# A change to a kernel

A Trainium2 kernel in Tile. Each change is traced through the code before it is run; then its result is given, and at the end why.

## The inputs

From the reference program:

~~~python
D_MODEL = 1024
BATCH = 1
SEQ = 256
DEPTH = 1
POOL_WINDOWS = (2, 4, 8, 16)
POOL_GROUPS = len(POOL_WINDOWS)
POOL_WIDTH = D_MODEL // 2
POOL_GROUP_DIM = POOL_WIDTH // POOL_GROUPS
ATTN_HEADS = 8
HEAD_DIM = 64
ATTN_WIDTH = ATTN_HEADS * HEAD_DIM
MOBA_BLOCK = 256
MOBA_TOPK = 3
MOBA_Q_CHUNK = 64
ROPE_THETA = 500000.0
ROT_DIM = HEAD_DIM // 4
N_BRANCHES = 2
IN_PROJ_WIDTH = POOL_WIDTH + 3 * ATTN_WIDTH + N_BRANCHES * D_MODEL
PEER_HEADS = 8
PEER_NKEYS = 128
PEER_EXPERTS = PEER_NKEYS * PEER_NKEYS
PEER_QDIM = 256
PEER_HALF = PEER_QDIM // 2
PEER_TOPK = 16
PEER_TOKEN_CHUNK = 128
EPS = 1e-6
NEG = -1e30
kernel_name = "hybrid_pool_moba_peer_adaln"
_drawn_inputs = setup_inputs
def setup_inputs(seed: int = 0) -> dict:
    key = jax.random.key(seed)
    ks = jax.random.split(key, 20)
    D = D_MODEL
    nrm = lambda k, shape, s: jax.random.normal(k, shape, jnp.float32) * s
    return {
        "x": nrm(ks[0], (BATCH, SEQ, D), 1.0),
        "c": nrm(ks[1], (BATCH, D), 1.0),
        "w_ada": nrm(ks[2], (DEPTH, D, 6 * D), 0.5 * D ** -0.5),
        "b_ada": nrm(ks[3], (DEPTH, 6 * D), 0.01),
        "norm_mix_g": 1.0 + nrm(ks[4], (DEPTH, D), 0.02),
        "w_in": nrm(ks[5], (DEPTH, D, IN_PROJ_WIDTH), D ** -0.5),
        "pool_w": nrm(ks[6], (DEPTH, POOL_GROUPS, POOL_GROUP_DIM, POOL_GROUP_DIM), POOL_GROUP_DIM ** -0.5),
        "pool_scale": 1.0 + nrm(ks[7], (DEPTH, POOL_WIDTH), 0.1),
        "w_branch_pool": nrm(ks[8], (DEPTH, POOL_WIDTH, D), POOL_WIDTH ** -0.5),
        "w_branch_attn": nrm(ks[9], (DEPTH, ATTN_WIDTH, D), ATTN_WIDTH ** -0.5),
        "w_out": nrm(ks[10], (DEPTH, D, D), D ** -0.5),
        "norm_ffn_g": 1.0 + nrm(ks[11], (DEPTH, D), 0.02),
        "peer_wq": nrm(ks[12], (DEPTH, D, PEER_HEADS * PEER_QDIM), D ** -0.5),
        "peer_sub_keys": nrm(ks[13], (DEPTH, PEER_HEADS, 2, PEER_NKEYS, PEER_HALF), PEER_HALF ** -0.5),
        "peer_u": nrm(ks[14], (DEPTH, PEER_EXPERTS, D), D ** -0.5),
        "peer_v": nrm(ks[15], (DEPTH, PEER_EXPERTS, D), 0.5),
        "norm_final_g": 1.0 + nrm(ks[16], (D,), 0.02),
    }
def setup_inputs(seed=0):
    import zlib
    import numpy as np
    out = dict(_drawn_inputs(seed))
    spreads = {}
    factors = {'b_ada': 4.771,
     'norm_mix_g': 8.0,
     'pool_scale': 3.198,
     'norm_ffn_g': 25.676,
     'norm_final_g': 8.698}
    for name, (base, spread) in spreads.items():
        noise = np.random.default_rng([zlib.crc32(name.encode()), seed]).standard_normal(out[name].shape)
        drawn = base * np.exp(spread * noise) if base else spread * noise
        out[name] = __import__('jax').numpy.asarray(drawn.astype(out[name].dtype))
    for name, factor in factors.items():
        out[name] = (out[name] * factor).astype(out[name].dtype)
    return out
~~~

## The kernel

This version passes the check below.

~~~python
from contextlib import ExitStack
import concourse.bass as bass
import concourse.tile as tile
from concourse import mybir
from concourse.masks import make_identity
from concourse._compat import with_exitstack
F32 = mybir.dt.float32
F32R = mybir.dt.float32r
BF16 = mybir.dt.bfloat16
I32 = mybir.dt.int32
U32 = mybir.dt.uint32
AF = mybir.ActivationFunctionType
ALU = mybir.AluOpType
AX = mybir.AxisListType
PSUM = bass.MemoryType.PSUM
P = 128
T = 256
D = 1024
KD = D // P
H = 8
DH = 64
NK = 128
TOPK = 16
WINDOWS = (2, 4, 8, 16)
EPS = 1e-6
LOWEST = -3.4028234663852886e38
CAND = [TOPK // (a + 1) for a in range(TOPK)]
NCAND = sum(CAND)
HALF = NK // 2
IW = 4
RAW = 7
END = 2
@with_exitstack
def layer_kernel(ctx: ExitStack, tc: tile.TileContext, A):
    nc = tc.nc
    V, S, G, PE = nc.vector, nc.scalar, nc.gpsimd, nc.tensor
    hid_stack = ExitStack()
    hid = hid_stack.enter_context(tc.tile_pool(name="hid", bufs=1, side="right", reuse_waits="tile"))
    const = ctx.enter_context(tc.tile_pool(name="const", bufs=1))
    keep = ctx.enter_context(tc.tile_pool(name="keep", bufs=1))
    stream = ctx.enter_context(tc.tile_pool(name="stream", bufs=2))
    serial = [0]
    def uid(s):
        serial[0] += 1
        return f"{s}_{serial[0]}"
    def load(src):
        t = stream.tile([P, 1024], F32, tag="raw", name=uid("raw"), bufs=RAW)
        nc.sync.dma_start(t, src)
        return t
    def split(t):
        hi = stream.tile([P, 1024], F32R, tag="whi", name=uid("whi"), bufs=2)
        lo = stream.tile([P, 1024], F32R, tag="wlo", name=uid("wlo"), bufs=2)
        split_into(hi, lo, t)
        return hi, lo
    def split_into(hi, lo, t):
        S.activation(hi, t, AF.Copy)
        V.tensor_tensor(lo, t, hi.bitcast(F32), op=ALU.subtract)
    def run(*gens):
        for g in gens:
            for _ in g:
                pass
    class Side:
        def __init__(self, gen):
            self.gen, self.credit, self.done = gen, 0.0, False
        def add(self, amount):
            self.credit += amount
            while self.credit > 0 and not self.done:
                try:
                    self.credit -= next(self.gen)
                except StopIteration:
                    self.done = True
        def flush(self):
            run(self.gen)
            self.done = True
    ident = const.tile([P, P], F32, name="ident")
    make_identity(nc, ident)
    ones = const.tile([P, P], F32, name="ones")
    V.memset(ones, 1.0)
    eps = const.tile([P, 1], F32, name="eps")
    V.memset(eps, EPS)
    pre_stack = ExitStack()
    pre = pre_stack.enter_context(tc.tile_pool(name="pre", bufs=1, reuse_waits="tile"))
    def const_load(name, key, shape, pool=pre):
        t = pool.tile(shape, F32, name=name)
        nc.sync.dma_start(t, A[key])
        return t
    c_act = keep.tile([P, D], F32, name="c_act")
    nc.sync.dma_start(c_act, A["c"])
    b_col = const_load("b_col", "b_col", [P, 48], keep)
    g_mix = const_load("g_mix", "g_mix", [P, KD])
    g_ffn = const_load("g_ffn", "g_ffn", [P, KD])
    g_out = const_load("g_out", "g_out", [P, KD], keep)
    xT = keep.tile([P, KD, T], F32, name="xT")
    sig = load(A["c"])
    S.activation(sig, sig, AF.Sigmoid)
    V.tensor_tensor(c_act, sig, c_act, op=ALU.mult)
    def mod_block(w, out):
        V.scalar_tensor_tensor(w, w, 1.0, c_act, op0=ALU.mult, op1=ALU.mult, accum_out=out)
    b_scale1 = pre.tile([P, KD], F32, name="b_scale1")
    V.tensor_scalar(b_scale1, b_col[:, KD : 2 * KD], 1.0, None, op0=ALU.add)
    def rstd_of(ss, pool, name):
        v = pool.tile([P, T], F32, tag="rs", name=uid(name), bufs=4)
        V.tensor_scalar(v, ss, 1.0 / D, EPS, op0=ALU.mult, op1=ALU.add)
        r = pool.tile([P, T], F32, tag="rs", name=uid(name), bufs=4)
        S.activation(r, ss, AF.Sqrt, bias=eps, scale=1.0 / D)
        V.reciprocal(r, r)
        q = pool.tile([P, T], F32, tag="rs", name=uid(name), bufs=4)
        V.tensor_tensor(q, r, r, op=ALU.mult)
        V.tensor_tensor(q, q, v, op=ALU.mult)
        V.tensor_scalar(q, q, -0.5, 1.5, op0=ALU.mult, op1=ALU.add)
        out = pool.tile([P, T], F32, tag="rs", name=uid(name), bufs=4)
        V.tensor_tensor(out, r, q, op=ALU.mult)
        return out
    h1 = hid.tile([P, KD, 2, T], F32R, name="h1")
    mix_stack = ExitStack()
    mix = mix_stack.enter_context(tc.tile_pool(name="mix", bufs=1, reuse_waits="tile"))
    with ExitStack() as st:
        first = st.enter_context(tc.tile_pool(name="first", bufs=1, side="right", reuse_waits="tile"))
        ps_in = st.enter_context(tc.tile_pool(name="ps_in", bufs=6, space=PSUM, reuse_waits="tile"))
        ps_t = st.enter_context(tc.tile_pool(name="ps_t", bufs=2, space=PSUM, reuse_waits="tile"))
        acc_in = [[ps_in.tile([P, 512], F32, tag="in", name=f"in{cc}{tt}") for tt in range(2)] for cc in range(3)]
        xn = first.tile([P, KD, T], F32, name="xn")
        mods = first.tile([P, 2, KD], F32, name="mods")
        dots = first.tile([P, 2, KD], F32, name="dots")
        V.memset(dots, 0.0)
        vw = None
        for k in range(KD):
            for sec in range(2):
                mod_block(load(A["w_mod"][sec, k]), dots[:, sec, k : k + 1])
            if k == 0:
                sq = first.tile([P, KD, T], F32, name="sq")
                ss = ps_t.tile([P, 512], F32, tag="t", name="ss1")
                for half in range(2):
                    ks = slice(4 * half, 4 * half + 4)
                    nc.sync.dma_start(xT[:, ks, :], A["x"][half])
                    S.activation(sq[:, ks, :], xT[:, ks, :], AF.Square)
                    for kk in range(4 * half, 4 * half + 4):
                        PE.matmul(ss[:, :T], ones, sq[:, kk, :], start=(kk == 0), stop=(kk == KD - 1))
                r1 = rstd_of(ss[:, :T], first, "rs1")
                for kk in range(KD):
                    V.tensor_tensor(xn[:, kk, :], xT[:, kk, :], r1, op=ALU.mult)
            V.tensor_tensor(mods[:, 0, k : k + 1], dots[:, 0, k : k + 1], b_col[:, k : k + 1], op=ALU.add)
            V.scalar_tensor_tensor(
                mods[:, 1, k : k + 1], dots[:, 1, k : k + 1], b_scale1[:, k : k + 1], g_mix[:, k : k + 1],
                op0=ALU.add, op1=ALU.mult,
            )
            f = first.tile([P, T], F32, tag="hf", name=f"h1f{k}", bufs=2)
            V.tensor_scalar(
                f, xn[:, k, :], mods[:, 1, k : k + 1], mods[:, 0, k : k + 1], op0=ALU.mult, op1=ALU.add
            )
            split_into(h1[:, k, 0, :], h1[:, k, 1, :], f)
            qkw = split(load(A["w_qk"][k]))
            if k % 2 == 0:
                vw = split(load(A["w_v"][k // 2]))
            for cc in range(3):
                hi, lo = qkw if cc < 2 else vw
                sl = slice(cc * 512, (cc + 1) * 512) if cc < 2 else slice((k % 2) * 512, (k % 2 + 1) * 512)
                for tt in range(2):
                    tl = slice(tt * P, (tt + 1) * P)
                    o = acc_in[cc][tt]
                    PE.matmul(o, h1[:, k, 0, tl], hi[:, sl], start=(k == 0), stop=False)
                    PE.matmul(o, h1[:, k, 0, tl], lo[:, sl], start=False, stop=False)
                    PE.matmul(o, h1[:, k, 1, tl], hi[:, sl], start=False, stop=(k == KD - 1))
        rope = [const_load(f"rope{tt}", f"rope{tt}", [P, 2, 8], mix) for tt in range(2)]
        qk = [mix.tile([P, 2, H, DH], F32, name=f"qk{tt}") for tt in range(2)]
        v_sb = [mix.tile([P, 512], F32, name=f"v{tt}") for tt in range(2)]
        for cc in range(2):
            for tt in range(2):
                o = qk[tt][:, cc]
                p3 = acc_in[cc][tt].rearrange("p (h d) -> p h d", h=H)
                S.activation(o, p3, AF.Copy)
                r = mix.tile([P, 4, H, 8], F32, tag="rope", name=f"rp{cc}{tt}", bufs=2)
                x12 = mix.tile([P, H, 16], F32, tag="x12", name=f"x12{cc}{tt}", bufs=2)
                V.tensor_copy(x12, o[:, :, 0:16])
                x1, x2 = x12[:, :, 0:8], x12[:, :, 8:16]
                cos = rope[tt][:, None, 0, :].to_broadcast([P, H, 8])
                sin = rope[tt][:, None, 1, :].to_broadcast([P, H, 8])
                V.tensor_tensor(r[:, 0], x1, cos, op=ALU.mult)
                V.tensor_tensor(r[:, 1], x2, sin, op=ALU.mult)
                V.tensor_tensor(r[:, 2], x1, sin, op=ALU.mult)
                V.tensor_tensor(r[:, 3], x2, cos, op=ALU.mult)
                V.tensor_tensor(o[:, :, 0:8], r[:, 0], r[:, 1], op=ALU.subtract)
                V.tensor_tensor(o[:, :, 8:16], r[:, 2], r[:, 3], op=ALU.add)
        for tt in range(2):
            S.activation(v_sb[tt], acc_in[2][tt], AF.Copy)
    post_stack = ExitStack()
    post = post_stack.enter_context(tc.tile_pool(name="post", bufs=1, side="right", reuse_waits="tile"))
    ps_stack = ExitStack()
    psum = ps_stack.enter_context(tc.tile_pool(name="psum", bufs=8, space=PSUM, reuse_waits="tile"))
    def bank(name):
        return psum.tile([P, 512], F32, tag="p", name=uid(name))
    def product(o, hi, lo, hT, ks, off=0, n=T):
        last = len(ks) - 1
        for j, k in enumerate(ks):
            sl = slice((off + j) * P, (off + j + 1) * P)
            PE.matmul(o, hi[:, sl], hT[:, k, 0, 0:n], start=(j == 0), stop=False)
            PE.matmul(o, hi[:, sl], hT[:, k, 1, 0:n], start=False, stop=False)
            PE.matmul(o, lo[:, sl], hT[:, k, 0, 0:n], start=False, stop=(j == last))
    mod_cols = {}
    def mod_section(sec):
        out = keep.tile([P, KD], F32, name=f"col{sec}")
        V.memset(out, 0.0)
        for k in range(KD):
            mod_block(load(A["w_mod"][sec, k]), out[:, k : k + 1])
            yield 1
        V.tensor_tensor(out, out, b_col[:, sec * KD : (sec + 1) * KD], op=ALU.add)
        mod_cols[sec] = out
    def mod_sections():
        yield from mod_section(2)
        yield from mod_section(4)
        yield from mod_section(3)
    mods_side = Side(mod_sections())
    u_sb = [mix.tile([P, 512], F32, name=f"u{tt}") for tt in range(2)]
    ps_u = [bank(f"u{tt}") for tt in range(2)]
    for k2 in range(4):
        hi, lo = split(load(A["w_u"][k2]))
        for kk in range(2):
            k = 2 * k2 + kk
            sl = slice(kk * 512, (kk + 1) * 512)
            for tt in range(2):
                tl = slice(tt * P, (tt + 1) * P)
                PE.matmul(ps_u[tt], h1[:, k, 0, tl], hi[:, sl], start=(k == 0), stop=False)
                PE.matmul(ps_u[tt], h1[:, k, 0, tl], lo[:, sl], start=False, stop=False)
                PE.matmul(ps_u[tt], h1[:, k, 1, tl], hi[:, sl], start=False, stop=(k == KD - 1))
    for tt in range(2):
        S.activation(u_sb[tt], ps_u[tt], AF.Copy)
    mask = const_load("mask", "mask", [P, T], mix)
    band = [const_load(f"band{s}", f"band{s}", [P, 4, T - s * P], mix) for s in range(2)]
    pool_w = const_load("pool_w", "pool_w", [P, 4, P], mix)
    pool_scale = const_load("pool_scale", "pool_scale", [P, 4], mix)
    att = post.tile([P, 4, 2, T], F32R, name="att")
    pooled = post.tile([P, 4, 2, T], F32R, name="pooled")
    def attention():
        qkT = [mix.tile([P, 4, T], F32, name=f"qkT{s}") for s in range(2)]
        for pr in range(4):
            for s in range(2):
                ps = bank(f"qkT{s}{pr}")
                for tt in range(2):
                    PE.transpose(
                        ps[:, tt * P : (tt + 1) * P],
                        qk[tt][:, s, 2 * pr : 2 * pr + 2, :].rearrange("p h d -> p (h d)"),
                        ident,
                    )
                S.activation(qkT[s][:, pr, :], ps[:, :T], AF.Copy)
                yield 1
        prob = [mix.tile([P, H, (tt + 1) * P], F32, name=f"prob{tt}") for tt in range(2)]
        nmxs = []
        for qt in (1, 0):
            n = (qt + 1) * P
            for p2 in range(2):
                for j in range(2):
                    ps = bank(f"sc{qt}{p2}{j}")
                    rows = slice(j * DH, (j + 1) * DH)
                    for q in range(2):
                        PE.matmul(
                            ps[:, q * n : (q + 1) * n],
                            qkT[0][rows, 2 * p2 + q, qt * P : (qt + 1) * P],
                            qkT[1][rows, 2 * p2 + q, 0:n],
                            start=True,
                            stop=True,
                        )
                    V.tensor_tensor(
                        prob[qt][:, 4 * p2 + j : 4 * p2 + 4 : 2, :],
                        ps[:, 0 : 2 * n].rearrange("p (q n) -> p q n", q=2),
                        mask[:, None, T - n :].to_broadcast([P, 2, n]),
                        op=ALU.add,
                    )
                    yield 1
            mx = mix.tile([P, H], F32, tag="mx", name=f"mx{qt}", bufs=2)
            V.tensor_reduce(mx, prob[qt], axis=AX.X, op=ALU.max)
            nmx = mix.tile([P, H], F32, tag="nmx", name=f"nmx{qt}", bufs=2)
            V.tensor_scalar(nmx, mx, -(DH**-0.5), None, op0=ALU.mult)
            nmxs.append(nmx)
            yield 1
        for qt, nmx in zip((1, 0), nmxs):
            n = (qt + 1) * P
            zs = mix.tile([P, H], F32, tag="zs", name=f"zs{qt}", bufs=2)
            for h in range(H):
                S.activation(
                    prob[qt][:, h, :], prob[qt][:, h, :], AF.Exp,
                    bias=nmx[:, h : h + 1], scale=DH**-0.5, accum_out=zs[:, h : h + 1],
                )
            rz = mix.tile([P, H], F32, tag="rz", name=f"rz{qt}", bufs=2)
            V.reciprocal(rz, zs)
            V.tensor_tensor(prob[qt], prob[qt], rz[:, :, None].to_broadcast([P, H, n]), op=ALU.mult)
            yield 1
        for pr in range(4):
            po = bank(f"pv{pr}")
            for j in range(2):
                h = 2 * pr + j
                ps = bank(f"pT{h}")
                PE.transpose(ps[:, 0:P], prob[0][:, h, :], ident)
                PE.transpose(ps[:, P : 2 * P], prob[1][:, h, 0:P], ident)
                PE.transpose(ps[:, 2 * P : 3 * P], prob[1][:, h, P : 2 * P], ident)
                pT = mix.tile([P, 3 * P], F32, tag="pT", name=f"pTs{h}", bufs=2)
                S.activation(pT, ps[:, : 3 * P], AF.Copy)
                rows = slice(j * DH, (j + 1) * DH)
                cols = slice(h * DH, (h + 1) * DH)
                yield 1
                PE.matmul(po[rows, 0:T], v_sb[0][:, cols], pT[:, 0:T], start=True, stop=False)
                PE.matmul(po[rows, P:T], v_sb[1][:, cols], pT[:, T:], start=False, stop=True)
            split_into(att[:, pr, 0, :], att[:, pr, 1, :], po[:, :T])
            yield 1
    def pooling():
        for g in range(4):
            cols = slice(g * P, (g + 1) * P)
            ps = bank(f"diff{g}")
            PE.matmul(ps[:, 0:T], u_sb[0][:, cols], band[0][:, g, :], start=True, stop=False)
            PE.matmul(ps[:, P:T], u_sb[1][:, cols], band[1][:, g, :], start=False, stop=True)
            diff = mix.tile([P, T], F32, tag="diff", name=f"diffs{g}", bufs=2)
            S.activation(diff, ps[:, :T], AF.Copy)
            yield 1
            ps2 = bank(f"mix{g}")
            PE.matmul(ps2[:, 0:T], pool_w[:, g, :], diff, start=True, stop=True)
            mixed = mix.tile([P, T], F32, tag="mixed", name=f"mixed{g}", bufs=2)
            V.tensor_scalar(mixed, ps2[:, :T], pool_scale[:, g : g + 1], None, op0=ALU.mult)
            split_into(pooled[:, g, 0, :], pooled[:, g, 1, :], mixed)
            yield 1
    def mixers():
        yield from attention()
        yield from pooling()
    zero = pre.tile([P, 512], F32, name="zero")
    V.memset(zero, 0.0)
    def clear():
        for tt in range(2):
            for q in range(8):
                nc.sync.dma_start(
                    A["wt"][tt][:, 16 * q : 16 * q + 16, :].rearrange("j (a b) t -> j a (b t)", a=4),
                    zero[:, None, :].to_broadcast([P, 4, 512]),
                )
                yield 1
    clear_side = Side(clear())
    side = Side(mixers())
    gate = post.tile([P, 16, T], F32, name="gate")
    for m in range(16):
        hi, lo = split(load(A["w_gate"][m]))
        ps = bank(f"gate{m}")
        product(ps[:, :T], hi, lo, h1, range(KD))
        S.activation(gate[:, m, :], ps[:, :T], AF.Sigmoid)
        side.add(3)
        mods_side.add(1)
        clear_side.add(0.25)
    side.flush()
    mix_stack.close()
    merged = post.tile([P, KD, 2, T], F32R, name="merged")
    for m in range(KD):
        hi, lo = split(load(A["w_branch"][m]))
        parts = []
        for b, src in enumerate((pooled, att)):
            ps = bank(f"br{m}_{b}")
            product(ps[:, :T], hi, lo, src, range(4), off=4 * b)
            t = post.tile([P, T], F32, tag="br", name=f"br{m}{b}s", bufs=4)
            V.tensor_tensor(t, ps[:, :T], gate[:, 8 * b + m, :], op=ALU.mult)
            parts.append(t)
        V.tensor_tensor(parts[0], parts[0], parts[1], op=ALU.add)
        split_into(merged[:, m, 0, :], merged[:, m, 1, :], parts[0])
        mods_side.add(1)
    warm = post.tile([P, 1], F32, name="warm")
    S.activation(warm, eps, AF.Sqrt)
    ss2 = bank("ss2")
    for m in range(KD):
        hi, lo = split(load(A["w_out"][m]))
        ps = bank(f"out{m}")
        product(ps[:, :T], hi, lo, merged, range(KD))
        V.scalar_tensor_tensor(
            xT[:, m, :], ps[:, :T], mod_cols[2][:, m : m + 1], xT[:, m, :], op0=ALU.mult, op1=ALU.add
        )
        sq = post.tile([P, T], F32, tag="sq2", name=f"sq2{m}", bufs=2)
        S.activation(sq, xT[:, m, :], AF.Square)
        PE.matmul(ss2[:, :T], ones, sq, start=(m == 0), stop=(m == KD - 1))
        mods_side.add(2)
    mods_side.flush()
    h2 = h1
    gs2 = post.tile([P, KD], F32, name="gs2")
    V.scalar_tensor_tensor(gs2, mod_cols[4], 1.0, g_ffn, op0=ALU.add, op1=ALU.mult)
    r2 = rstd_of(ss2[:, :T], post, "rs2")
    for k in range(KD):
        y = post.tile([P, T], F32, tag="h2y", name=f"h2y{k}", bufs=2)
        V.tensor_tensor(y, xT[:, k, :], r2, op=ALU.mult)
        f = post.tile([P, T], F32, tag="h2f", name=f"h2f{k}", bufs=2)
        sc, bi = gs2[:, k : k + 1], mod_cols[3][:, k : k + 1]
        S.activation(f, y, AF.Identity, bias=bi, scale=sc)
        S.activation(h2[:, k, 0, :], f, AF.Copy)
        V.tensor_tensor(h2[:, k, 1, :], f, h2[:, k, 0, :].bitcast(F32), op=ALU.subtract)
    post_stack.close()
    pre_stack.close()
    big = ctx.enter_context(tc.tile_pool(name="big", bufs=1, reuse_waits="tile"))
    act = big.tile([P, NK, T], F32, name="act")
    tail = act[:, HALF:, :].rearrange("p i t -> p (i t)")
    used = [0]
    def scratch(*shape, dtype=F32):
        n = 1
        for d in shape:
            n *= d
        t = tail[:, used[0] : used[0] + n]
        used[0] += n
        assert used[0] <= (NK - HALF) * T
        if dtype != F32:
            t = t.bitcast(dtype)
        if len(shape) > 1:
            names = "abcd"[: len(shape)]
            t = t.rearrange(
                f"p ({' '.join(names)}) -> p {' '.join(names)}", **{n: d for n, d in zip(names, shape)}
            )
        return t
    pos = const.tile([P, NCAND], F32, name="pos")
    G.iota(pos, pattern=[[1, NCAND]], base=0, channel_multiplier=0, allow_small_or_imprecise_dtypes=True)
    scores = [scratch(2 * H, NK) for tt in range(2)]
    sv = [scratch(H, 2, TOPK) for tt in range(2)]
    si = [scratch(H, 2, TOPK, dtype=U32) for tt in range(2)]
    s2s = [scratch(NK) for _ in range(4)]
    sf = scratch(H, 2, TOPK)
    cand, cexp = scratch(H, NCAND), scratch(H, NCAND)
    cv, cf, ef = (scratch(H, TOPK) for _ in range(3))
    ci = scratch(H, TOPK, dtype=U32)
    c2s = [scratch(NCAND) for _ in range(2)]
    eqs = [scratch(TOPK, NCAND) for _ in range(2)]
    ei = scratch(3, P, dtype=I32)
    gz = scratch(2, H)
    def halves(tt, ms):
        s = scores[tt]
        for m in ms:
            v = sv[tt][:, m // 2, m % 2, :]
            ix = si[tt][:, m // 2, m % 2, :]
            s2 = s2s[m % 4]
            V.max(v[:, 0:8], s[:, m, :])
            V.max_index(ix[:, 0:8], v[:, 0:8], s[:, m, :])
            yield 0.4
            V.match_replace(s2, v[:, 0:8], s[:, m, :], LOWEST)
            V.max(v[:, 8:16], s2)
            V.max_index(ix[:, 8:16], v[:, 8:16], s2)
            yield 0.7
    def candidates(out, a_of, b_of, op):
        o = 0
        for a, n in enumerate(CAND):
            V.tensor_tensor(
                out[:, :, o : o + n],
                a_of[:, :, a : a + 1].to_broadcast([P, H, n]),
                b_of[:, :, 0:n],
                op=op,
            )
            o += n
            yield 0.12
    def pairs(tt):
        gw = g_w[tt].rearrange("p (h k) -> p h k", h=H)
        V.tensor_copy(sf, si[tt])
        V.tensor_scalar(sf[:, :, 0, :], sf[:, :, 0, :], float(NK), None, op0=ALU.mult)
        yield 0.5
        yield from candidates(cand, sv[tt][:, :, 0, :], sv[tt][:, :, 1, :], ALU.add)
        yield from candidates(cexp, sf[:, :, 0, :], sf[:, :, 1, :], ALU.add)
        for h in range(H):
            V.max(cv[:, h, 0:8], cand[:, h, :])
            V.max_index(ci[:, h, 0:8], cv[:, h, 0:8], cand[:, h, :])
            c2 = c2s[h % 2]
            V.match_replace(c2, cv[:, h, 0:8], cand[:, h, :], LOWEST)
            V.max(cv[:, h, 8:16], c2)
            V.max_index(ci[:, h, 8:16], cv[:, h, 8:16], c2)
            yield 0.7
        V.tensor_copy(cf, ci)
        V.tensor_tensor(gw, cv, cv[:, :, 0:1].to_broadcast([P, H, TOPK]), op=ALU.subtract)
        S.activation(gw, gw, AF.Exp)
        V.tensor_reduce(gz[:, 0], gw, axis=AX.X, op=ALU.add)
        V.reciprocal(gz[:, 1], gz[:, 0])
        V.tensor_tensor(gw, gw, gz[:, 1, :, None].to_broadcast([P, H, TOPK]), op=ALU.mult)
        yield 1.0
        for h in range(H):
            eq = eqs[h % 2]
            V.tensor_tensor(
                eq,
                cf[:, h, :, None].to_broadcast([P, TOPK, NCAND]),
                pos[:, None, :].to_broadcast([P, TOPK, NCAND]),
                op=ALU.is_equal,
            )
            yield 0.9
            V.tensor_tensor(eq, eq, cexp[:, h, None, :].to_broadcast([P, TOPK, NCAND]), op=ALU.mult)
            yield 0.9
            V.tensor_reduce(ef[:, h, :], eq, axis=AX.X, op=ALU.add)
            yield 0.9
        V.tensor_copy(ei[:, 0, :], ef.rearrange("p h k -> p (h k)"))
        V.tensor_scalar(
            ei[:, 1, :], ei[:, 0, :], NK - 1, 14, op0=ALU.bitwise_and, op1=ALU.logical_shift_left
        )
        V.tensor_scalar(
            ei[:, 2, :], ei[:, 0, :], 7, 7, op0=ALU.logical_shift_right, op1=ALU.logical_shift_left
        )
        V.tensor_tensor(ei[:, 1, :], ei[:, 1, :], ei[:, 2, :], op=ALU.bitwise_or)
        V.tensor_tensor(g_at[tt], ei[:, 1, :], token.to_broadcast([P, P]), op=ALU.bitwise_or)
        yield 0.8
        place(tt)
    g_at = [keep.tile([P, P], I32, name=f"g_at{tt}") for tt in range(2)]
    g_w = [keep.tile([P, P], F32, name=f"g_w{tt}") for tt in range(2)]
    token = keep.tile([P, 1], I32, name="token")
    G.iota(token, pattern=[[0, 1]], base=0, channel_multiplier=1)
    def place(tt):
        rows = A["wt"][tt].rearrange("j i (t o) -> (j i t) o", o=1)
        for h in range(H):
            mine = []
            for s in range(h * TOPK, (h + 1) * TOPK):
                d = G.indirect_dma_start(
                    out=rows, out_offset=bass.IndirectOffsetOnAxis(ap=g_at[tt][:, s : s + 1], axis=0),
                    in_=g_w[tt][:, s : s + 1], in_offset=None, compute_op=ALU.add,
                )
                for e in mine:
                    tc.declare_no_dep(d.ins, e.ins, reason="experts of one head differ, and so do tokens")
                mine.append(d)
    keys = [load(A["keys"][s]) for s in range(2)]
    def chain(*gens):
        for g in gens:
            yield from g
    side = Side(iter(()))
    for m4 in range(4):
        ps_s = [bank(f"s{m4}{tt}") for tt in range(2)]
        for m2 in range(2):
            ws = [split(load(A["w_q"][4 * m4 + 2 * m2 + j])) for j in range(2)]
            ps_q = [bank(f"q{m4}{m2}{j}") for j in range(2)]
            if m4 == 0 and m2 == 0:
                for k in range(KD):
                    for (hi, lo), ps in zip(ws, ps_q):
                        sl = slice(k * P, (k + 1) * P)
                        PE.matmul(ps[:, :T], hi[:, sl], h2[:, k, 0, :], start=(k == 0), stop=False)
                        PE.matmul(ps[:, :T], hi[:, sl], h2[:, k, 1, :], start=False, stop=False)
                        PE.matmul(ps[:, :T], lo[:, sl], h2[:, k, 0, :], start=False, stop=(k == KD - 1))
            for j in range(2):
                mm = 2 * m2 + j
                m = 4 * m4 + mm
                if m > 1:
                    product(ps_q[j][:, :T], *ws[j], h2, range(KD))
                qT = stream.tile([P, T], F32, tag="qT", name=f"qT{m}", bufs=2)
                S.activation(qT, ps_q[j][:, :T], AF.Copy)
                for tt in range(2):
                    PE.matmul(
                        ps_s[tt][:, mm * P : (mm + 1) * P],
                        qT[:, tt * P : (tt + 1) * P],
                        keys[m // 8][:, (m % 8) * P : (m % 8 + 1) * P],
                        start=True,
                        stop=True,
                    )
                side.add(2.0)
                clear_side.add(0.75)
        for tt in range(2):
            S.activation(
                scores[tt][:, 4 * m4 : 4 * m4 + 4, :],
                ps_s[tt].rearrange("p (m n) -> p m n", m=4),
                AF.Copy,
            )
        side = Side(chain(side.gen, halves(1, range(4 * m4, 4 * m4 + 4)), halves(0, range(4 * m4, 4 * m4 + 4))))
    side = Side(chain(side.gen, pairs(1), pairs(0), mod_section(5)))
    for i in range(NK):
        if i == HALF:
            side.flush()
        hi, lo = split(load(A["u"][i]))
        ps = bank("u")
        for k in range(KD):
            sl = slice(k * P, (k + 1) * P)
            PE.matmul(ps, hi[:, sl], h2[:, k, :, :], start=(k == 0), stop=False)
            PE.matmul(ps[:, T:], lo[:, sl], h2[:, k, 0, :], start=False, stop=(k == KD - 1))
        rest = stream.tile([P, T], F32, tag="qT", name=uid("rest"), bufs=2)
        S.activation(rest, ps[:, T:], AF.Copy)
        V.tensor_tensor(rest, ps[:, :T], rest, op=ALU.add)
        S.activation(act[:, i, :], rest, AF.Gelu)
        side.add(1.4)
    hid_stack.close()
    late = ctx.enter_context(tc.tile_pool(name="late", bufs=2, side="right", reuse_waits="tile"))
    acc = [bank(f"acc{m}") for m in range(KD)]
    warm2 = late.tile([P, 1], F32, name="warm2", bufs=1)
    S.activation(warm2, eps, AF.Sqrt)
    last = []
    def v_step(i, m, hi, lo, w):
        sl = slice(m * P, (m + 1) * P)
        PE.matmul(acc[m], hi[:, sl], w, start=(i == 0), stop=False)
        PE.matmul(acc[m][:, T:], lo[:, sl], w[:, 0, :], start=False, stop=(i == NK - 1))
    for i in range(NK):
        if i % IW == 0:
            wt = late.tile([P, 2, IW, P], F32, tag="wt", name=uid("wt"))
            for tt in range(2):
                nc.sync.dma_start(wt[:, tt], A["wt"][tt][:, i : i + IW, :])
        hi, lo = split(load(A["v"][i]))
        a2 = act[:, i, :].rearrange("p (a t) -> p a t", a=2)
        V.tensor_tensor(a2, a2, wt[:, :, i % IW, :], op=ALU.mult)
        w = late.tile([P, 2, T], F32R, tag="w", name=uid("w"))
        split_into(w[:, 0, :], w[:, 1, :], act[:, i, :])
        if i < NK - END:
            for m in range(KD):
                v_step(i, m, hi, lo, w)
        else:
            last.append((i, hi, lo, w))
    gate2 = mod_cols[5]
    for m in range(KD):
        for i, hi, lo, w in last:
            v_step(i, m, hi, lo, w)
        for o in (acc[m][:, :T], acc[m][:, T:]):
            V.scalar_tensor_tensor(
                xT[:, m, :], o, gate2[:, m : m + 1], xT[:, m, :], op0=ALU.mult, op1=ALU.add
            )
        if m == 0:
            ss3 = bank("ss3")
        sq = late.tile([P, T], F32, tag="sq3", name=uid("sq3"))
        S.activation(sq, xT[:, m, :], AF.Square)
        PE.matmul(ss3[:, :T], ones, sq, start=(m == 0), stop=(m == KD - 1))
    r3 = rstd_of(ss3[:, :T], late, "rs3")
    for m2 in range(4):
        for m in range(2 * m2, 2 * m2 + 2):
            V.scalar_tensor_tensor(xT[:, m, :], xT[:, m, :], g_out[:, m : m + 1], r3, op0=ALU.mult, op1=ALU.mult)
        nc.sync.dma_start(A["out"][m2], xT[:, 2 * m2 : 2 * m2 + 2, :])
    ps_stack.close()
def _arrays(inputs):
    import numpy as np
    f = {k: np.asarray(v) for k, v in inputs.items()}
    c = np.ascontiguousarray
    def row_tiles(w):
        n = w.shape[1] // 512
        return c(w.reshape(4, 2, P, n, 512).transpose(3, 0, 2, 1, 4).reshape(n, 4, P, 1024))
    def col_tiles(w):
        k, n = w.shape[0] // P, w.shape[1] // P
        return c(w.reshape(k, P, n, P).transpose(2, 1, 0, 3).reshape(n, P, k * P))
    def cols(v):
        return c(v.reshape(-1, P).T)
    w_in = f["w_in"][0]
    w_ada = f["w_ada"][0]
    half = 8
    inv = np.float32(500000.0) ** (-np.arange(half, dtype=np.float32) / np.float32(half))
    ang = np.arange(T, dtype=np.float32)[:, None] * inv[None, :]
    rope = np.stack([np.cos(ang), np.sin(ang)], axis=1).astype(np.float32)
    mask = np.zeros((P, T), np.float32)
    mask[:, P:][np.triu_indices(P, 1)] = -1e30
    band = np.zeros((T, 4, T), np.float32)
    for g, w in enumerate(WINDOWS):
        for t in range(T):
            lo = max(t + 1 - w, 0)
            band[lo : t + 1, g, t] = np.float32(1.0) / np.float32(t + 1 - lo)
            band[t, g, t] -= np.float32(1.0)
    arrays = {
        "x": c(f["x"][0].T.reshape(2, 4, P, T).transpose(0, 2, 1, 3)),
        "c": c(np.broadcast_to(f["c"], (P, D))),
        "b_col": cols(f["b_ada"][0]),
        "g_mix": cols(f["norm_mix_g"][0]),
        "g_ffn": cols(f["norm_ffn_g"][0]),
        "g_out": cols(f["norm_final_g"]),
        "w_mod": c(w_ada.T.reshape(6, KD, P, D)),
        "w_qk": c(w_in[:, 512:1536].reshape(KD, P, 1024)),
        "w_v": row_tiles(w_in[:, 1536:2048])[0],
        "w_u": row_tiles(w_in[:, :512])[0],
        "w_gate": col_tiles(w_in[:, 2048:]),
        "w_branch": col_tiles(np.concatenate([f["w_branch_pool"][0], f["w_branch_attn"][0]], axis=0)),
        "w_out": col_tiles(f["w_out"][0]),
        "w_q": col_tiles(f["peer_wq"][0]),
        "keys": c(f["peer_sub_keys"][0].transpose(3, 0, 1, 2).reshape(P, 2, 1024).transpose(1, 0, 2)),
        "pool_w": c(f["pool_w"][0].transpose(1, 0, 2)),
        "pool_scale": cols(f["pool_scale"][0]),
        "u": c(f["peer_u"][0].reshape(NK, NK, KD, P).transpose(0, 3, 2, 1).reshape(NK, P, D)),
        "v": c(f["peer_v"][0].reshape(NK, NK, D)),
        "rope0": c(rope[:P]),
        "rope1": c(rope[P:]),
        "mask": mask,
        "band0": c(band[:P]),
        "band1": c(band[P:, :, P:]),
    }
    return arrays
def kernel(**inputs):
    import numpy as np
    import concourse.bacc as bacc
    from concourse.bass_utils import run_bass_kernel_spmd
    nc = bacc.Bacc("TRN2", target_bir_lowering=False, num_devices=1)
    arrays, aps = {}, {}
    for name, a in _arrays(inputs).items():
        arrays[f"in_{name}"] = a
        aps[name] = nc.dram_tensor(f"in_{name}", a.shape, mybir.dt.from_np(a.dtype), kind="ExternalInput").ap()
    aps["wt"] = [nc.dram_tensor(f"wt{tt}", (NK, NK, P), F32, kind="Internal").ap() for tt in range(2)]
    aps["out"] = nc.dram_tensor("out_y", (4, P, 2, T), F32, kind="ExternalOutput").ap()
    with tile.TileContext(nc) as tc:
        layer_kernel(tc, aps)
    r = run_bass_kernel_spmd(nc, [arrays], core_ids=[0])
    y = np.asarray(r.results[0]["out_y"])
    return np.ascontiguousarray(y.transpose(0, 2, 1, 3).reshape(D, T).T).reshape(1, T, D)
~~~

## The check

Each version is built for the chip and then run in the instruction-level simulator with its race detector on. The run must end, and the outputs must be finite and agree with the reference within bounds. A version can fail by a data race, a semaphore race, a deadlock, NaN or inf, wrong values, a read of memory that it has not written, or a refusal by the build. The simulator fills memory that was never written with NaN and refuses most reads of bytes that still belong to an earlier tile. Tile gives a tile its slot at its first write; tiles of one tag take their slots in the order in which the code first writes them, while other ready work may be reordered; a deadlock over slots is found when the kernel is built.

## Change 1, to the kernel above

~~~diff
--- before.py
+++ after.py
@@ -30,6 +30,7 @@
 IW = 4
 RAW = 7
 END = 2
+HG = 2
 @with_exitstack
 def layer_kernel(ctx: ExitStack, tc: tile.TileContext, A):
     nc = tc.nc
@@ -85,15 +86,15 @@
         nc.sync.dma_start(t, A[key])
         return t
     c_act = keep.tile([P, D], F32, name="c_act")
-    nc.sync.dma_start(c_act, A["c"])
     b_col = const_load("b_col", "b_col", [P, 48], keep)
     g_mix = const_load("g_mix", "g_mix", [P, KD])
     g_ffn = const_load("g_ffn", "g_ffn", [P, KD])
     g_out = const_load("g_out", "g_out", [P, KD], keep)
     xT = keep.tile([P, KD, T], F32, name="xT")
-    sig = load(A["c"])
-    S.activation(sig, sig, AF.Sigmoid)
-    V.tensor_tensor(c_act, sig, c_act, op=ALU.mult)
+    c_in = load(A["c"])
+    sig = stream.tile([P, 1024], F32, tag="raw", name=uid("raw"), bufs=RAW)
+    S.activation(sig, c_in, AF.Sigmoid)
+    V.tensor_tensor(c_act, sig, c_in, op=ALU.mult)
     def mod_block(w, out):
         V.scalar_tensor_tensor(w, w, 1.0, c_act, op0=ALU.mult, op1=ALU.mult, accum_out=out)
     b_scale1 = pre.tile([P, KD], F32, name="b_scale1")
@@ -138,7 +139,7 @@
                         PE.matmul(ss[:, :T], ones, sq[:, kk, :], start=(kk == 0), stop=(kk == KD - 1))
                 r1 = rstd_of(ss[:, :T], first, "rs1")
                 for kk in range(KD):
-                    V.tensor_tensor(xn[:, kk, :], xT[:, kk, :], r1, op=ALU.mult)
+                    G.tensor_tensor(xn[:, kk, :], xT[:, kk, :], r1, op=ALU.mult)
             V.tensor_tensor(mods[:, 0, k : k + 1], dots[:, 0, k : k + 1], b_col[:, k : k + 1], op=ALU.add)
             V.scalar_tensor_tensor(
                 mods[:, 1, k : k + 1], dots[:, 1, k : k + 1], b_scale1[:, k : k + 1], g_mix[:, k : k + 1],
@@ -339,7 +340,7 @@
         S.activation(gate[:, m, :], ps[:, :T], AF.Sigmoid)
         side.add(3)
         mods_side.add(1)
-        clear_side.add(0.25)
+        clear_side.add(0.1)
     side.flush()
     mix_stack.close()
     merged = post.tile([P, KD, 2, T], F32R, name="merged")
@@ -430,25 +431,33 @@
             V.max(v[:, 8:16], s2)
             V.max_index(ix[:, 8:16], v[:, 8:16], s2)
             yield 0.7
-    def candidates(out, a_of, b_of, op):
-        o = 0
-        for a, n in enumerate(CAND):
+    def candidates(out, a_of, b_of):
+        o, a = 0, 0
+        while a < TOPK:
+            n, e = CAND[a], a + 1
+            while e < TOPK and CAND[e] == n:
+                e += 1
             V.tensor_tensor(
-                out[:, :, o : o + n],
-                a_of[:, :, a : a + 1].to_broadcast([P, H, n]),
-                b_of[:, :, 0:n],
-                op=op,
+                out[:, :, o : o + n * (e - a)].rearrange("p h (a b) -> p h a b", b=n),
+                a_of[:, :, a:e, None].to_broadcast([P, H, e - a, n]),
+                b_of[:, :, None, 0:n].to_broadcast([P, H, e - a, n]),
+                op=ALU.add,
             )
-            o += n
-            yield 0.12
+            o, a = o + n * (e - a), e
+            yield 0.2
     def pairs(tt):
-        gw = g_w[tt].rearrange("p (h k) -> p h k", h=H)
         V.tensor_copy(sf, si[tt])
         V.tensor_scalar(sf[:, :, 0, :], sf[:, :, 0, :], float(NK), None, op0=ALU.mult)
         yield 0.5
-        yield from candidates(cand, sv[tt][:, :, 0, :], sv[tt][:, :, 1, :], ALU.add)
-        yield from candidates(cexp, sf[:, :, 0, :], sf[:, :, 1, :], ALU.add)
-        for h in range(H):
+        yield from candidates(cand, sv[tt][:, :, 0, :], sv[tt][:, :, 1, :])
+        yield from candidates(cexp, sf[:, :, 0, :], sf[:, :, 1, :])
+        for h0 in range(0, H, HG):
+            yield from best(tt, h0)
+    def best(tt, h0):
+        hs = slice(h0, h0 + HG)
+        n = HG * TOPK
+        sl = slice(h0 * TOPK, h0 * TOPK + n)
+        for h in range(h0, h0 + HG):
             V.max(cv[:, h, 0:8], cand[:, h, :])
             V.max_index(ci[:, h, 0:8], cv[:, h, 0:8], cand[:, h, :])
             c2 = c2s[h % 2]
@@ -456,14 +465,15 @@
             V.max(cv[:, h, 8:16], c2)
             V.max_index(ci[:, h, 8:16], cv[:, h, 8:16], c2)
             yield 0.7
-        V.tensor_copy(cf, ci)
-        V.tensor_tensor(gw, cv, cv[:, :, 0:1].to_broadcast([P, H, TOPK]), op=ALU.subtract)
+        gw = g_w[tt][:, sl].rearrange("p (h k) -> p h k", h=HG)
+        V.tensor_copy(cf[:, hs], ci[:, hs])
+        V.tensor_tensor(gw, cv[:, hs], cv[:, hs, 0:1].to_broadcast([P, HG, TOPK]), op=ALU.subtract)
         S.activation(gw, gw, AF.Exp)
-        V.tensor_reduce(gz[:, 0], gw, axis=AX.X, op=ALU.add)
-        V.reciprocal(gz[:, 1], gz[:, 0])
-        V.tensor_tensor(gw, gw, gz[:, 1, :, None].to_broadcast([P, H, TOPK]), op=ALU.mult)
-        yield 1.0
-        for h in range(H):
+        V.tensor_reduce(gz[:, 0, hs], gw, axis=AX.X, op=ALU.add)
+        V.reciprocal(gz[:, 1, hs], gz[:, 0, hs])
+        V.tensor_tensor(gw, gw, gz[:, 1, hs, None].to_broadcast([P, HG, TOPK]), op=ALU.mult)
+        yield 0.7
+        for h in range(h0, h0 + HG):
             eq = eqs[h % 2]
             V.tensor_tensor(
                 eq,
@@ -476,24 +486,21 @@
             yield 0.9
             V.tensor_reduce(ef[:, h, :], eq, axis=AX.X, op=ALU.add)
             yield 0.9
-        V.tensor_copy(ei[:, 0, :], ef.rearrange("p h k -> p (h k)"))
-        V.tensor_scalar(
-            ei[:, 1, :], ei[:, 0, :], NK - 1, 14, op0=ALU.bitwise_and, op1=ALU.logical_shift_left
-        )
-        V.tensor_scalar(
-            ei[:, 2, :], ei[:, 0, :], 7, 7, op0=ALU.logical_shift_right, op1=ALU.logical_shift_left
-        )
-        V.tensor_tensor(ei[:, 1, :], ei[:, 1, :], ei[:, 2, :], op=ALU.bitwise_or)
-        V.tensor_tensor(g_at[tt], ei[:, 1, :], token.to_broadcast([P, P]), op=ALU.bitwise_or)
-        yield 0.8
-        place(tt)
+        e = ei[:, :, sl]
+        V.tensor_copy(e[:, 0], ef[:, hs].rearrange("p h k -> p (h k)"))
+        V.tensor_scalar(e[:, 1], e[:, 0], NK - 1, 14, op0=ALU.bitwise_and, op1=ALU.logical_shift_left)
+        V.tensor_scalar(e[:, 2], e[:, 0], 7, 7, op0=ALU.logical_shift_right, op1=ALU.logical_shift_left)
+        V.tensor_tensor(e[:, 1], e[:, 1], e[:, 2], op=ALU.bitwise_or)
+        V.tensor_tensor(g_at[tt][:, sl], e[:, 1], token.to_broadcast([P, n]), op=ALU.bitwise_or)
+        place(tt, h0)
+        yield 0.6
     g_at = [keep.tile([P, P], I32, name=f"g_at{tt}") for tt in range(2)]
     g_w = [keep.tile([P, P], F32, name=f"g_w{tt}") for tt in range(2)]
     token = keep.tile([P, 1], I32, name="token")
     G.iota(token, pattern=[[0, 1]], base=0, channel_multiplier=1)
-    def place(tt):
+    def place(tt, h0):
         rows = A["wt"][tt].rearrange("j i (t o) -> (j i t) o", o=1)
-        for h in range(H):
+        for h in range(h0, h0 + HG):
             mine = []
             for s in range(h * TOPK, (h + 1) * TOPK):
                 d = G.indirect_dma_start(
@@ -536,7 +543,7 @@
                         stop=True,
                     )
                 side.add(2.0)
-                clear_side.add(0.75)
+                clear_side.add(0.7)
         for tt in range(2):
             S.activation(
                 scores[tt][:, 4 * m4 : 4 * m4 + 4, :],
@@ -550,14 +557,8 @@
             side.flush()
         hi, lo = split(load(A["u"][i]))
         ps = bank("u")
-        for k in range(KD):
-            sl = slice(k * P, (k + 1) * P)
-            PE.matmul(ps, hi[:, sl], h2[:, k, :, :], start=(k == 0), stop=False)
-            PE.matmul(ps[:, T:], lo[:, sl], h2[:, k, 0, :], start=False, stop=(k == KD - 1))
-        rest = stream.tile([P, T], F32, tag="qT", name=uid("rest"), bufs=2)
-        S.activation(rest, ps[:, T:], AF.Copy)
-        V.tensor_tensor(rest, ps[:, :T], rest, op=ALU.add)
-        S.activation(act[:, i, :], rest, AF.Gelu)
+        product(ps[:, :T], hi, lo, h2, range(KD))
+        S.activation(act[:, i, :], ps[:, :T], AF.Gelu)
         side.add(1.4)
     hid_stack.close()
     late = ctx.enter_context(tc.tile_pool(name="late", bufs=2, side="right", reuse_waits="tile"))
~~~

### Trace

1. The diff in order.
 - `HG = 2` is a new constant.
 - `c_act` loses its own DMA. `c_in` and `sig` are now two tiles of tag "raw", which has 7 slots.
 - The `xn` multiply moves from `V` to `G`.
 - `clear_side.add(0.25)` becomes 0.1 in the gate loop.
 - `candidates` groups equal values of `CAND` into one instruction over (h, a, b).
 - `pairs` is cut into `best(tt, h0)` over two heads each, with slices of `cf`, `cv`, `gz`, `ef`, `ei`, `g_w`, `g_at`.
 - `place` takes `h0`.
 - `clear_side.add(0.75)` becomes 0.7 in the query loop.
 - The expert `u` loop uses `product` on half a bank, and Gelu reads PSUM directly. The `rest` tile goes away.

2. The start. `c_in = load(A["c"])` fills one raw slot, and `S.activation(sig, c_in, AF.Sigmoid)` writes a second. `V.tensor_tensor(c_act, sig, c_in, ...)` is then the first writer of `c_act`, over its full [P, 1024]. Both inputs are written before it, and two raw slots of seven are in use with no cycle. Later `mod_block` reads of `c_act` follow by Tile's tracking.

3. `G.tensor_tensor(xn[:, kk, :], xT[:, kk, :], r1, ...)`. Is any operand in PSUM? `r1` comes from `rstd_of`, whose result is `out = pool.tile(...)` in pool `first`, which is SBUF. `xT` and `xn` are SBUF too. The engine may do this, each core works on its own partitions, and Tile supplies the waits around it. This is legal.

4. `candidates`. `CAND` is 16, 8, 5, 4, 3, 2, 2, 2, then eight ones, and `NCAND` is 50.
 - First trip: a=0, e=1, n=16, columns 0 to 16.
 - Middle trip: a=5, n=2, e grows to 8. Here o = 16+8+5+4+3 = 36, so the columns are 36 to 42, split as 3 by 2.
 - Last trip: a=8, n=1, e=16, columns 42 to 50.
 - All 50 columns are written, in the old order. Inputs are [P, H, e-a, n] with zero steps for the broadcasts, which is three free dimensions in each pattern. The Trainium skill's VectorE scalar-operand page describes the tensor-tensor form as three 3-D patterns, which leaves room for that if the partition is counted apart.

5. `best`, at h0=0, 2, 4, 6. At h0=2: `hs` is 2:4, n=32, `sl` is 32:64. `gw` is [P, 2, 16], and `gz[:, 0, hs]` is [P, 2]. `ef[:, hs]` flattens to 32 contiguous columns, and `e = ei[:, :, sl]` gives [P, 3, 32]. `g_at[tt][:, sl]` and `token.to_broadcast([P, n])` agree. `place(tt, h0)` scatters columns 32 to 63, all just written. At h0=6 the columns are 96 to 127. The softmax is per head, so the grouping changes no value. `sf`, `cand` and `cexp` are written before any `best`, and the next `pairs` rewrites them under tracked dependences.

6. The `u` loop. `product(ps[:, :T], hi, lo, h2, range(KD))` adds hi·h2hi, hi·h2lo and lo·h2hi, the same three terms as before. `start` is set only on the first matmul in the bank, `stop` on the last. Gelu reads columns 0 to 255, all of them written. The bank's other half is untouched and unread.

7. `clear_side`. The generator `clear` has 2·8 = 16 DMAs, each followed by `yield 1`. `Side.add` does `self.credit += amount` and steps while credit is above zero, so the number of steps after a total credit C is C rounded up.
 - Before the change: 16·0.25 = 4, then 16·0.75 = 12. C = 16, so 16 DMAs.
 - Does the new total still reach all sixteen? In the gate loop, m=0 brings credit to 0.1, one step, leaving -0.9. About m=10 (m=9 if rounding leaves a tiny positive value) there is a second step. After m=15 credit is 1.6-2 = -0.4.
 - In the query loop, 4·2·2 = 16 adds of 0.7 make 11.2. Credit before steps is 10.8, so eleven steps. The total is 13 and the final credit is about -0.2, far from any rounding edge.

8. Is there a later call that drains the generator? The printed code has `side.flush()` twice and `mods_side.flush()` once. `clear_side` appears only at its construction and in the two `add` calls. So three DMAs are never traced. Steps 1 to 8 are tt=0, q=0 to 7, and steps 9 to 13 are tt=1, q=0 to 4. Missing are tt=1, q=5, 6, 7, that is `A["wt"][1][:, 80:128, :]`.

9. Who else writes those bytes? `wt1` is `kind="Internal"`, so no input fills it. Only `place(1, h0)` writes it, with `compute_op=ALU.add`, and only at the chosen experts' words. The DMA page of the Trainium skill says an accumulating DMA reads its destination and writes it later. Its old value there is NaN, and NaN plus a weight stays NaN. Each token picks 8·16 = 128 of 16384 words, so almost all of the region is not even touched.

10. Where it surfaces. In the final loop, `nc.sync.dma_start(wt[:, tt], A["wt"][tt][:, i : i + IW, :])` at i=80, tt=1 reads NaN. If the run goes on past that load, `V.tensor_tensor(a2, a2, wt[:, :, i % IW, :], op=ALU.mult)` would make tokens 128 to 255 of `act[:, 80, :]` NaN. `split_into` would then carry it to `w`, the matmuls would add it to `acc[m]` in those columns, and `xT` and `out` would become NaN for every feature of half the tokens. At i=0 to 79 the data is clean, and for tt=0 everywhere. The scatter of `place(1, ...)` into rows with i of 80 or more meets NaN still earlier.

11. The `zero` tile: clears issued after `pre_stack.close()` read it under its tile's release, and their number only falls from 12 to 11. The scatter of each head is still ordered against the issued clears and against other heads, since `declare_no_dep` covers only `mine` within one head.

12. Weighing. No build refusal, race or slot cycle shows in the other hunks. The missing three clears are certain on every schedule, since the count is fixed at trace time. The cause is a DRAM region never written. Since such memory holds NaN rather than another tile's bytes, the expected symptom is NaN on the way and in the output, with an outright report of an unwritten read as the second possibility. The forecast is a failure by NaN.

Verdict before the run: it produces NaN or inf (chance of passing: 3 in 100).

### Result

The version produced NaN or inf.

~~~text
NonfiniteError: wt1 has 65536 nan elements, 100%
~~~

## Trying a fix

Steps 7, 8 and 10 found it: three clears of `A["wt"][1]` are never traced. The 65536 NaN elements of `wt1` equal 128·4·128, one `wt` load of `IW` rows, likely at i=80. A repair must issue the remaining clears before `pairs(1)` scatters.

~~~diff
--- before.py
+++ after.py
@@ -552,4 +552,5 @@
             )
         side = Side(chain(side.gen, halves(1, range(4 * m4, 4 * m4 + 4)), halves(0, range(4 * m4, 4 * m4 + 4))))
+    clear_side.flush()
     side = Side(chain(side.gen, pairs(1), pairs(0), mod_section(5)))
     for i in range(NK):
~~~

The flush drains the generator whatever the two rates add up to, so all 16 clears stand before the first `place` in program order, and Tile orders the scatters behind them. The three late clears read `zero` after its pool closed and after `act` has writers, as the passing kernel's clears did; they depend on no later work, so a slot cycle is unlikely. A numeric fault hidden behind the NaN is the remaining small risk. Chance of passing: 91 in 100.

The patched version passed the check.

The pass confirms that the undrained clears were the fault and that the change's other hunks pass along with them, though no run tested one alone; the patched version was not run on a chip. The patch cures the fault and keeps both lower rates. It gives up only the spreading of the last three clears over the query loop. A query rate of 0.95 would also reach all 16 there.

## Why change 1 failed

The rule comes from the code: the target of an accumulate needs an initial write, and so does every word that the final loop loads, scattered to or not. Here only `clear()` supplies it, since `wt1` is `kind="Internal"`. `Side.add` gives no promise that its generator ends. Before the change the lines were protected by arithmetic alone: 16·0.25 + 16·0.75 gave exactly the 16 steps needed, with no flush.

A chip would be harmed too (not run): it would add weights to whatever DRAM held, and multiply the activations of experts in rows 80 to 127, for tokens 128 to 255, by those leftovers.

The trace in hindsight. Steps 7 and 8 decided it, and the recount agrees with them.

The result settles the doubt in step 12: the report is of NaN elements, not of an unwritten read. The count fits the load in step 10, not the scatter that step 10 places earlier.

Step 4 left the dimension count of the grouped `candidates` operands hedged, and step 11 leaned on the builder's handling of `zero` after `pre_stack.close()`. The patched version keeps both and passed the check, which says nothing about a chip. The trace named no second fault, and none showed.

To carry over. When a change alters the credits that pace a generator of required work, sum them against the total of its yields and look for a final flush. Here the zeroing of an accumulate target hung on a total credit above 15, since the steps are the total rounded up: it was 16 before the change and 12.8 after it.
